# A change to a kernel

A Trainium2 kernel in raw Bass. Each change is traced through the code before it is run; then its result is given, and at the end why.

## The inputs

From the reference program:

~~~python
D_MODEL = 1024
BATCH = 1
SEQ = 256
DEPTH = 2
HEAD_DIM = 64
N_HEADS = D_MODEL // HEAD_DIM
N_HEADS_MOBA = N_HEADS // 2
N_HEADS_DIL = N_HEADS - N_HEADS_MOBA
D_MOBA = N_HEADS_MOBA * HEAD_DIM
D_DIL = N_HEADS_DIL * HEAD_DIM
D_FF = 4 * D_MODEL
MOBA_BLOCK = 256
MOBA_TOPK = 3
MOBA_Q_BLOCK = 32
DILATED_CONFIGS = ((128, 1), (512, 4), (2048, 16))
DIL_Q_BLOCK = 64
ROPE_THETA = 10000.0
NORM_EPS = 1e-6
NEG_INF = -1e30
kernel_name = "hymba_moba_dilated_hybrid"
_drawn_inputs = setup_inputs
def setup_inputs(seed: int = 0) -> dict:
    key = jax.random.key(seed)
    ks = jax.random.split(key, 10)
    f32 = jnp.float32
    return {
        "x": jax.random.normal(ks[0], (BATCH, SEQ, D_MODEL), f32),
        "attn_norm": 1.0 + 0.02 * jax.random.normal(ks[1], (DEPTH, D_MODEL), f32),
        "w_in": jax.random.normal(ks[2], (DEPTH, D_MODEL, 3 * D_MODEL), f32) * D_MODEL ** -0.5,
        "moba_out_norm": 1.0 + 0.02 * jax.random.normal(ks[3], (DEPTH, D_MOBA), f32),
        "dil_out_norm": 1.0 + 0.02 * jax.random.normal(ks[4], (DEPTH, D_DIL), f32),
        "w_out": jax.random.normal(ks[5], (DEPTH, D_MODEL, D_MODEL), f32) * (2 * D_MODEL) ** -0.5,
        "mlp_norm": 1.0 + 0.02 * jax.random.normal(ks[6], (DEPTH, D_MODEL), f32),
        "w_up": jax.random.normal(ks[7], (DEPTH, D_MODEL, D_FF), f32) * D_MODEL ** -0.5,
        "w_down": jax.random.normal(ks[8], (DEPTH, D_FF, D_MODEL), f32) * D_FF ** -0.5,
        "final_norm": 1.0 + 0.02 * jax.random.normal(ks[9], (D_MODEL,), f32),
    }
def setup_inputs(seed=0):
    import zlib
    import numpy as np
    out = dict(_drawn_inputs(seed))
    spreads = {}
    factors = {}
    for name, (base, spread) in spreads.items():
        noise = np.random.default_rng([zlib.crc32(name.encode()), seed]).standard_normal(out[name].shape)
        drawn = base * np.exp(spread * noise) if base else spread * noise
        out[name] = __import__('jax').numpy.asarray(drawn.astype(out[name].dtype))
    for name, factor in factors.items():
        out[name] = (out[name] * factor).astype(out[name].dtype)
    return out
~~~

## The kernel

This version passes the check below. Parts that the changes do not touch are left out, as marked.

~~~python
import math
import numpy as np
import concourse.bass as bass
from concourse import mybir
from contextlib import ExitStack
F32 = mybir.dt.float32
F32R = mybir.dt.float32r
BF16 = mybir.dt.bfloat16
ALU = mybir.AluOpType
ACT = mybir.ActivationFunctionType
P = 128
D_MODEL = 1024
SEQ = 256
DEPTH = 2
HEAD_DIM = 64
# ... lines 16 to 18 left out
D_SET = SET_HEADS * HEAD_DIM
D_FF = 4 * D_MODEL
SCALE = HEAD_DIM ** -0.5
DILATED_CONFIGS = ((128, 1), (512, 4), (2048, 16))
ROPE_THETA = 10000.0
NORM_EPS = 1e-6
NEG_INF = -1e30
TOK = SEQ // P
KT = D_MODEL // P
BANK = 512
CHUNK = 2048
UNIT = CHUNK // 2
RING = 4
UNITS_HELD = 2 * RING
GROUPS = 3 * D_MODEL // BANK
IN_CHUNKS = 2 * GROUPS
OUT_CHUNKS = D_MODEL * D_MODEL // (P * CHUNK)
ATT_UNITS = 2 * (IN_CHUNKS + OUT_CHUNKS)
UPS = D_FF // BANK * 2
CHUNKS = IN_CHUNKS + OUT_CHUNKS + 2 * UPS
UNITS = 2 * CHUNKS
FIRST_UP = IN_CHUNKS + OUT_CHUNKS
HI_AHEAD = 6
LO_AHEAD = 4
VISITS = CHUNKS // RING
MLP_TURNS = (UPS - 2) // 2
SPLIT_TURNS = MLP_TURNS - 1
GROUP_COLUMNS = [3, 4, 5, 0, 1, 2]
ROPE_GROUPS = {0: 0, 1: 1, 3: 2, 4: 3}
V_GROUPS = {2: 0, 5: 1}
# ... lines 49 to 58 left out
TR_X, TR_D, TR_A, TR_M, TRS = 0, 4, 6, 8, 12
ST_X, ST_D, ST_A, ST_M, STATS = 0, 1, 2, 3, 4
def hybrid_kernel(nc, x_d, w_in, w_out, w_up, w_down, final_g, gain_rows_d, ident_d, masks_d, rope_d,
                  out_d):
    ctx = ExitStack()
    with ctx:
        def sb(name, shape, dt=F32):
            return ctx.enter_context(nc.sbuf_tensor(name, [P, *shape], dt))
        def sem(name):
            return ctx.enter_context(nc.semaphore(name))
        raw = sb("raw", [RING, CHUNK])
        w_hi = sb("w_hi", [RING, CHUNK], F32R)
        w_lo = sb("w_lo", [RING, CHUNK], F32R)
        x = sb("x", [TOK, D_MODEL])
        xt_hi = sb("xt_hi", [KT, SEQ], F32R)
        xt_lo = sb("xt_lo", [KT, SEQ], F32R)
        ot_hi = sb("ot_hi", [KT, SEQ], F32R)
        ot_lo = sb("ot_lo", [KT, SEQ], F32R)
        squares = sb("squares", [TOK, D_MODEL], BF16)
        rope_a = sb("rope_a", [TOK, D_SET])
        rope_b = sb("rope_b", [TOK, D_SET])
# ... lines 80 to 83 left out
        scores = sb("scores", [2, 3 * P])
        probs = sb("probs", [2, 3 * P])
        probs_t = sb("probs_t", [2, 3 * P])
        row_max = sb("row_max", [2, TOK])
        row_bias = sb("row_bias", [2, TOK])
        row_sum = sb("row_sum", [TOK, N_HEADS])
        row_inv = sb("row_inv", [TOK, N_HEADS])
        o = sb("o", [TOK, D_SET])
        up_relu = sb("up_relu", [2 * SEQ])
        up_sq = sb("up_sq", [2 * SEQ])
        h_hi = sb("h_hi", [2, 2, SEQ], F32R)
        h_lo = sb("h_lo", [2, 2, SEQ], F32R)
        masks = sb("masks", [2, 2 * P])
# ... lines 97 to 106 stand in the diff
        rstd = sb("rstd", [STATS, TOK])
        powers = sb("powers", [2, TOK])
        banks = [ctx.enter_context(nc.psum_tensor(f"bank{n}", [P, BANK], F32)) for n in range(8)]
# ... lines 110 to 116 stand in the diff
        final_gain_loaded = sem("final_gain_loaded")
        powers_set = sem("powers_set")
        gains_turned = sem("gains_turned")
        gains_kept = sem("gains_kept")
        raw_ready = [sem(f"raw_ready{n}") for n in range(RING)]
        hi_done = sem("hi_done")
        split_done = sem("split_done")
        weights_used = sem("weights_used")
        x_updated = sem("x_updated")
        x_mid = sem("x_mid")
        x_d_added = sem("x_d_added")
        turned = sem("turned")
        turned_hi = sem("turned_hi")
        turned_lo = sem("turned_lo")
        summed = sem("summed")
        mean_done = sem("mean_done")
        rstd_done = sem("rstd_done")
        rope_scaled = sem("rope_scaled")
        gains_done = sem("gains_done")
# ... lines 136 to 141 left out
        masked = sem("masked")
        bias_done = sem("bias_done")
        exp_done = sem("exp_done")
        p_turned = sem("p_turned")
        p_copied = sem("p_copied")
# ... lines 147 to 154 stand in the diff
        h_split = sem("h_split")
        x_gained = sem("x_gained")
        final_0 = sem("final_0")
# ... lines 158 to 171 stand in the diff
            for (other, _), value in zip(others, values):
# ... lines 173 to 182 stand in the diff
                    .then_inc(raw_ready[slot], 16)
# ... lines 184 to 190 stand in the diff
                    c = IN_CHUNKS + n
                    k = 2 * ((n + 2) % OUT_CHUNKS)
                    load(l, c, c % RING, at(out_v[:, :, k:k + 2, :], l), 2)
                def load_up(l, c, i, slot):
                    src = up_v[bass.ds(l, 1), :, :, bass.ds(i * SEQ, SEQ)]
                    load(l, c, slot, src.rearrange("a p k n -> p (a k) n"), KT)
                def load_down(l, c, i, slot):
                    src = down_v[bass.ds(l, 1), :, bass.ds(i * 2, 2), :]
                    load(l, c, slot, src.rearrange("a p k n -> p (a k) n"), 2)
                load_up(l, FIRST_UP, 0, FIRST_UP % RING)
                with sp.Fori(0, MLP_TURNS) as j:
                    c = j * 4 + (FIRST_UP + 1)
# ... lines 203 to 211 left out
            for n in range(2):
                cols = slice(n * BANK, (n + 1) * BANK)
                sp.wait_ge(final_0, n + 1)
                sp.dma_start(out_d[0][0:P, cols], x[:, 0, cols]).then_inc(out_written, 16)
            sp.wait_ge(out_written, 16 * 4)
        @block.gpsimd
        def _(pool):
            pool.memset(powers[:, 0, :], -0.5).then_inc(powers_set, 1)
            pool.memset(powers[:, 1, :], -1.0).then_inc(powers_set, 1)
            def inverse_rms(l, n, width):
                wait_all(pool, (powers_set, 2), (summed, l * STATS + n + 2))
                pool.tensor_scalar(means[:, n, :], sums[:, n, :], 1.0 / width, NORM_EPS,
                                   ALU.mult, ALU.add).then_inc(mean_done, 1)
                pool.wait_ge(mean_done, l * STATS + n + 1)
                pool.tensor_tensor(rstd[:, n, :], means[:, n, :], powers[:, int(n == ST_M), :],
                                   ALU.pow).then_inc(rstd_done, 1)
            def rope_sum(l, j, t):
# ... lines 229 to 231 left out
                pool.tensor_tensor(roped[:, j % 2, t, :], rope_a[:, t, :], rope_b[:, t, :], ALU.add)\
                    .then_inc(rope_done, 1)
            with pool.Fori(0, DEPTH) as l:
                inverse_rms(l, ST_X, D_MODEL)
                wait_all(pool, (rope_loaded, 16), (rstd_done, l * STATS + ST_X + 1))
                for t in range(TOK):
                    last = pool.tensor_scalar(rope_r[:, t, :], rope_tab[:, t, :],
                                              rstd[:, ST_X, t:t + 1], None, ALU.mult)
                last.then_inc(rope_scaled, 1)
                for j in range(4):
                    for t in range(TOK):
                        rope_sum(l, j, t)
# ... lines 244 to 269 stand in the diff
                                          scale=gains[:, gain0 + k:gain0 + k + 1])
                last.then_inc(turned_hi, 1)
            def square_sums(l, n, src, width):
                act.wait_ge(summed, l * STATS + n + 1)
                for t in range(TOK):
# ... lines 275 to 286 stand in the diff
                    if s in V_AT:
                        g = V_AT[s]
                        act.wait_ge(weights_used, used(l, 4 * g + 3))
                        act.wait_ge(rstd_done, l * STATS + ST_X + 1)
                        for t in range(TOK):
                            last = act.activation(v[:, V_GROUPS[g], t, :], banks[2 * (g % 2) + t][:, :],
                                                  ACT.Copy, scale=rstd[:, ST_X, t:t + 1])
                        last.then_inc(v_done, 1)
# ... lines 295 to 305 left out
                    if s in QK_AT:
# ... lines 307 to 309 left out
                        for t in range(TOK):
                            cols = slice(0, P) if t == 0 else slice(P, 3 * P)
                            last = act.activation(probs[:, h % 2, cols], scores[:, h % 2, cols], ACT.Exp,
                                                  scale=SCALE, bias=row_bias[:, h % 2, t:t + 1],
                                                  accum_out=row_sum[:, t, h:h + 1])
                        last.then_inc(exp_done, 1)
# ... lines 316 to 319 left out
                    if s == TURN_A:
                        turned_to_hi(l, TR_A, s_banks[0], ot_hi, 4, 2 * KT)
                    if s == TAIL:
                        turned_to_hi(l, TR_A + 1, s_banks[1], ot_hi, 6, 2 * KT + 2)
                        square_sums(l, ST_A, o, D_SET)
                    if s % 2 == 0 and u < 2 * (FIRST_UP + 2):
                        hi(l, u // 2, u // 2 % RING, u % 2, visit(l, u // 2))
                for n in range(4):
                    turned_to_hi(l, TR_M + n, banks[n], xt_hi, 2 * n, KT + 2 * n)
                square_sums(l, ST_M, x, D_MODEL)
                def h_to_hi(l, i, b):
                    act.wait_ge(h_done, l * UPS + i + 1)
                    act.wait_ge(weights_used, used(l, i * 4 + (2 * (FIRST_UP - 2) + 1)))
                    act.copy(h_hi[:, b, :, :], up_sq[:, :].rearrange("p (a b) -> p a b", a=2))\
                        .then_inc(h_hi_done, 1)
                def hi_chunk(l, c, slot, seen):
                    for half in range(2):
                        hi(l, c, slot, half, seen)
                hi_chunk(l, FIRST_UP + 2, (FIRST_UP + 2) % RING, visit(l, FIRST_UP + 2))
                h_to_hi(l, 0, 0)
                for c in (FIRST_UP + 3, FIRST_UP + 4):
                    hi_chunk(l, c, c % RING, visit(l, c))
                with act.Fori(0, SPLIT_TURNS) as j:
                    for b in range(2):
                        h_to_hi(l, j * 2 + (1 + b), (1 + b) % 2)
                        for c in (FIRST_UP + 5 + 2 * b, FIRST_UP + 6 + 2 * b):
                            hi_chunk(l, j * 4 + c, c % RING, visit(l, c) + j * 16)
                h_to_hi(l, UPS - 3, 1)
                for c in (CHUNKS - 3, CHUNKS - 2):
                    hi_chunk(l, c, c % RING, visit(l, c))
                h_to_hi(l, UPS - 2, 0)
# ... lines 351 to 367 stand in the diff
                act.dma_start(out_d[0][t * P:(t + 1) * P, n * BANK:(n + 1) * BANK],
                              x[:, t, n * BANK:(n + 1) * BANK]).then_inc(out_written, 16)
        @block.vector
        def _(dve):
            dve.sem_inc(split_done, UNITS_HELD)
            dve.sem_inc(x_updated, 2 * TOK)
            def lo(l, c, slot, half):
                dve.wait_ge(hi_done, l * UNITS + c * 2 + (half + 1))
                part = slice(half * UNIT, (half + 1) * UNIT)
                dve.tensor_tensor(w_lo[:, slot, part], raw[:, slot, part],
                                  w_hi[:, slot, part].bitcast(F32), ALU.subtract).then_inc(split_done, 1)
            def turned_to_lo(l, n, bank, hi_t, lo_t, k0, gain0):
                dve.wait_ge(turned_hi, l * TRS + n + 1)
                for k in range(2):
                    last = dve.scalar_tensor_tensor(
                        out=lo_t[:, k0 + k, :], in0=bank[:, k * SEQ:(k + 1) * SEQ],
                        scalar=gains[:, gain0 + k:gain0 + k + 1], in1=hi_t[:, k0 + k, :].bitcast(F32),
                        op0=ALU.mult, op1=ALU.subtract)
                last.then_inc(turned_lo, 1)
            def add_to_x(bank, t, n, stat, done):
                part = x[:, t, n * BANK:(n + 1) * BANK]
                dve.scalar_tensor_tensor(out=part, in0=bank[:, :], scalar=rstd[:, stat, t:t + 1], in1=part,
                                         op0=ALU.mult, op1=ALU.add).then_inc(done, 1)
            def rope_products(l, g, t):
                j = ROPE_GROUPS[g]
                dve.wait_ge(weights_used, used(l, 4 * g + 3))
# ... lines 394 to 396 left out
                bank = banks[2 * (g % 2) + t]
                cos, sin, neg = (rope_r[:, t, n * HALF:(n + 1) * HALF] for n in range(3))
                def wide(table, n):
                    return table.unsqueeze(1).broadcast_to([P, n, HALF])
                halves = bank[:, :].rearrange("p (a c) -> p a c", c=HALF)
                dve.tensor_tensor(rope_a[:, t, :].rearrange("p (a c) -> p a c", c=HALF), halves,
                                  wide(cos, 2 * SET_HEADS), ALU.mult)
                b = rope_b[:, t, :].rearrange("p (a c) -> p a c", c=HALF)
                dve.tensor_tensor(b[:, 0::2, :], halves[:, 1::2, :], wide(neg, SET_HEADS), ALU.mult)
# ... lines 406 to 425 stand in the diff
                        four = O_AT[s]
                        heads = slice(4 * four, 4 * four + 4)
                        dve.wait_ge(pv_done, l * N_HEADS + 4 * four + 4 + 2)
                        dve.reciprocal(row_inv[:, :, heads], row_sum[:, :, heads]).then_inc(inv_done, 1)
                        dve.wait_ge(inv_done, l * 4 + four + 1)
                        if four == 2:
                            dve.wait_ge(summed, l * STATS + ST_D + 2)
                        cols = four % 2 * 4 * HEAD_DIM
                        for t in range(TOK):
                            last = dve.tensor_tensor(
                                o[:, t, cols:cols + 4 * HEAD_DIM].rearrange("p (h d) -> p h d", h=4),
                                o_bank[:, t * 4 * HEAD_DIM:(t + 1) * 4 * HEAD_DIM].rearrange("p (h d) -> p h d", h=4),
                                row_inv[:, t, heads].unsqueeze(2).broadcast_to([P, 4, HEAD_DIM]), ALU.mult)
                        last.then_inc(o_done, 1)
                    if s in QK_AT:
# ... lines 441 to 444 left out
                        bank = s_banks[h % 2]
                        dve.tensor_tensor_reduce(out=scores[:, h % 2, 0:P], in0=bank[:, 0:P], in1=m[:, P:2 * P],
                                                 scale=1.0, scalar=-3.0e38, op0=ALU.add, op1=ALU.max,
                                                 accum_out=row_max[:, h % 2, 0:1])
                        dve.tensor_tensor_reduce(out=scores[:, h % 2, P:3 * P], in0=bank[:, P:3 * P], in1=m,
                                                 scale=1.0, scalar=-3.0e38, op0=ALU.add, op1=ALU.max,
                                                 accum_out=row_max[:, h % 2, 1:2]).then_inc(masked, 1)
# ... lines 452 to 457 left out
                    if s == TURN_D:
                        for n in range(2):
                            turned_to_lo(l, TR_D + n, s_banks[n], ot_hi, ot_lo, 2 * n, 2 * KT + 4 + 2 * n)
                    if s == TURN_A:
                        turned_to_lo(l, TR_A, s_banks[0], ot_hi, ot_lo, 4, 2 * KT)
                    if s == TAIL:
                        turned_to_lo(l, TR_A + 1, s_banks[1], ot_hi, ot_lo, 6, 2 * KT + 2)
                    if s in X_AT:
                        n, t = divmod(X_AT[s], TOK)
                        if X_AT[s] == 0:
# ... lines 468 to 489 stand in the diff
                    dve.wait_ge(h_hi_done, l * UPS + i + 1)
                    dve.tensor_tensor(h_lo[:, b, :, :], up_sq[:, :].rearrange("p (a b) -> p a b", a=2),
                                      h_hi[:, b, :, :].bitcast(F32), ALU.subtract).then_inc(h_split, 1)
# ... lines 493 to 505 stand in the diff
                        c = FIRST_UP + 5 + 2 * b
                        slice_and_split(l, j * 2 + (1 + b), (1 + b) % 2, j * 4 + (c - 4), j * 4 + c, c % RING)
                        lo_chunk(l, j * 4 + (c + 1), (c + 1) % RING)
# ... lines 509 to 541 stand in the diff
            pe.sem_inc(qk_turned, 4)
            pe.sem_inc(p_turned, 2)
            pe.sem_inc(pv_done, 2)
            pe.wait_ge(gains_loaded, 32)
# ... lines 546 to 552 stand in the diff
                pe.matmul(out, s_hi, m_hi, start=first, stop=False)
                pe.matmul(out, s_hi, m_lo, start=False, stop=False)
                return pe.matmul(out, s_lo, m_hi, start=False, stop=last)
            def turn(l, n, bank, src, k0):
                for k in range(2):
                    for t in range(TOK):
                        last = pe.transpose(bank[:, k * SEQ + t * P:k * SEQ + (t + 1) * P],
                                            src[:, t, (k0 + k) * P:(k0 + k + 1) * P], ident[:, :])
                last.then_inc(turned, 1)
            def project_in(l, s):
# ... lines 563 to 565 left out
                cols = slice((k % 4) * BANK, (k % 4 + 1) * BANK)
                if s % 2 == 0:
                    unit_ready(l, c, u % 2)
                if g == 0 and k % 2 == 0:
                    pe.wait_ge(turned_lo, l * TRS + TR_X + k // 2 + 1)
# ... lines 571 to 574 left out
                for t in range(TOK):
                    tok = slice(t * P, (t + 1) * P)
                    last = three(banks[2 * (g % 2) + t][:, :], xt_hi[:, k, tok], xt_lo[:, k, tok],
                                 w_hi[:, c % RING, cols], w_lo[:, c % RING, cols], k == 0, k == KT - 1)
                    if t == TOK - 1 and s % 2 == 1:
                        last.then_inc(weights_used, 1)
            def project_out(l, acc, k, u, t, n, first, last):
                c = u // 2
                cols = slice((u % 2) * UNIT + n * BANK, (u % 2) * UNIT + (n + 1) * BANK)
# ... lines 584 to 586 left out
            def attention(l, s):
                if s in QKT_AT:
# ... lines 589 to 593 left out
                    for k in range(2):
                        for t in range(TOK):
                            f = 2 * (n % 2) + k
                            last = pe.transpose(t_bank[:, k * SEQ + t * P:k * SEQ + (t + 1) * P],
                                                roped[:, j % 2, t, f * P:(f + 1) * P], ident[:, :])
                    last.then_inc(qk_turned, 1)
                if s in PT_AT:
# ... lines 601 to 604 left out
                    for n in range(3):
                        last = pe.transpose(t_bank[:, n * P:(n + 1) * P], probs[:, h % 2, n * P:(n + 1) * P],
                                            ident[:, :])
                    last.then_inc(p_turned, 1)
                if s in PV_AT:
# ... lines 610 to 615 left out
                    cols = slice(hh * HEAD_DIM, (hh + 1) * HEAD_DIM)
# ... lines 617 to 623 left out
                if s in QK_AT:
# ... lines 625 to 629 left out
                    if h == SET_HEADS:
                        pe.wait_ge(turned_lo, l * TRS + TR_D + 2)
                    if hh >= 2:
                        pe.wait_ge(masked, l * N_HEADS + h - 1)
                    bank = s_banks[h % 2]
                    pe.matmul(bank[:, 0:P], q_t[rows, hh // 2, 0:P], k_t[rows, hh // 2, 0:P],
                              start=True, stop=True)
                    pe.matmul(bank[:, P:3 * P], q_t[rows, hh // 2, P:2 * P], k_t[rows, hh // 2, :],
                              start=True, stop=True).then_inc(scored, 1)
                if s == TURN_D:
                    pe.wait_ge(o_done, l * 4 + 2)
                    pe.wait_ge(masked, l * N_HEADS + SET_HEADS)
                    for n in range(2):
                        turn(l, TR_D + n, s_banks[n], o, 2 * n)
                if s == TURN_A:
# ... lines 645 to 677 stand in the diff
                    for t in range(TOK):
                        for n in range(2):
                            cols = slice(j * UNIT + n * BANK, j * UNIT + (n + 1) * BANK)
                            tok = slice(t * P, (t + 1) * P)
                            mm = three(acc_d[t][n][:, :], h_hi[:, b, j, tok], h_lo[:, b, j, tok],
# ... lines 683 to 693 stand in the diff
                for u in range(2 * IN_CHUNKS, 2 * IN_CHUNKS + 4, 2):
                    k0 = u - 2 * IN_CHUNKS
                    for t in range(TOK):
                        for k in range(k0, k0 + 2):
                            if t == 0:
                                unit_ready(l, u // 2, k - k0)
                                if k % 2 == 0:
                                    pe.wait_ge(turned_lo, l * TRS + TR_D + k // 2 + 1)
                            elif k == 0:
                                pe.wait_ge(v_done, l * 2 + 2)
                            for n in range(2):
                                mm = project_out(l, acc_d, k, u + k - k0, t, n, k == 0, k == 3)
                            if t == TOK - 1:
                                mm.then_inc(weights_used, 1)
# ... lines 708 to 711 left out
                pe.wait_ge(turned_lo, l * TRS + TR_A + 1)
# ... lines 713 to 717 left out
                turn(l, TR_A + 1, s_banks[1], o, 2)
                for n in (1, 0):
                    if n == 0:
                        pe.wait_ge(turned_lo, l * TRS + TR_A + 2)
                    for k in range(2):
                        mm = project_out(l, acc_a, 4 + k, u0 + k, 1, n, k == 0, False)
                        if n == 0:
# ... lines 725 to 749 stand in the diff
    ident = np.eye(P, dtype=np.float32)
    inv = (1.0 / ROPE_THETA ** (np.arange(0, HEAD_DIM, 2, dtype=np.float64) / HEAD_DIM)).astype(np.float32)
    ang = (np.arange(SEQ, dtype=np.float32)[:, None] * inv[None, :]).astype(np.float64)
    rope = np.concatenate([np.cos(ang), np.sin(ang), -np.sin(ang)], axis=1).astype(np.float32)
    rope = np.ascontiguousarray(rope.reshape(TOK, P, 3 * HALF).transpose(1, 0, 2))
# ... lines 755 to 761 left out
def kernel(**inputs):
    import numpy as _np
    import concourse.bacc as _bacc
    from concourse import mybir as _mybir
    from concourse.bass_utils import run_bass_kernel_spmd as _run
# ... lines 767 to 773 stand in the diff
            for n, a in arrays.items()]
    args.append(nc.dram_tensor("out", (1, SEQ, D_MODEL), _mybir.dt.float32, kind="ExternalOutput").ap())
    hybrid_kernel(nc, *args)
    r = _run(nc, [arrays], core_ids=[0])
    return r.results[0]["out"]
~~~

## The check

Each version is built for the chip and then run in the instruction-level simulator with its race detector on. The run must end, and the outputs must be finite and agree with the reference within bounds. A version can fail by a data race, a semaphore race, a deadlock, NaN or inf, wrong values, a read of memory that it has not written, or a refusal by the build. The simulator fills memory that was never written with NaN and refuses most reads of bytes that still belong to an earlier tile.

## Change 1, to the kernel above

~~~diff
--- before.py
+++ after.py
@@ -97,10 +97,11 @@
         ident = sb("ident", [P])
         rope_tab = sb("rope_tab", [TOK, 3 * HALF])
         rope_r = sb("rope_r", [TOK, 3 * HALF])
-        n_gains = DEPTH * (2 * KT + 2 * 4)
+        layer_gains = 2 * KT + 2 * 4
+        n_gains = DEPTH * layer_gains
         gain_rows = ctx.enter_context(nc.sbuf_tensor("gain_rows", [n_gains, P], F32))
-        gains_all = sb("gains_all", [n_gains])
-        gains = sb("gains", [2 * KT + 2 * 4])
+        gains_all = sb("gains_all", [n_gains + layer_gains])
+        gains = sb("gains", [layer_gains])
         final_gain = sb("final_gain", [D_MODEL])
         sums = sb("sums", [STATS, TOK])
         means = sb("means", [STATS, TOK])
@@ -110,7 +111,8 @@
         s_banks, t_bank, o_bank = banks[4:6], banks[6], banks[7]
         acc_d = [[banks[2 * t + n] for n in range(2)] for t in range(TOK)]
         acc_a = [[banks[4], banks[6]], [banks[5], banks[7]]]
-        x_loaded = sem("x_loaded")
+        up_0 = [banks[4], banks[6]]
+        x_loaded = [sem(f"x_loaded{n}") for n in range(2)]
         masks_loaded = sem("masks_loaded")
         gains_loaded = sem("gains_loaded")
         rope_loaded = sem("rope_loaded")
@@ -147,8 +149,8 @@
         pv_done = sem("pv_done")
         inv_done = sem("inv_done")
         o_done = sem("o_done")
-        acc_a_half = sem("acc_a_half")
-        acc_mlp_half = sem("acc_mlp_half")
+        acc_a_done = sem("acc_a_done")
+        acc_mlp_done = sem("acc_mlp_done")
         relu_done = sem("relu_done")
         h_done = sem("h_done")
         h_hi_done = sem("h_hi_done")
@@ -158,14 +160,16 @@
         final_1 = sem("final_1")
         out_written = sem("out_written")
         block = ctx.enter_context(nc.Block())
+        x_v = x_d[0].rearrange("(t p) n -> p t n", p=P)
         in_v = w_in.rearrange("l (k p) n -> l p k n", p=P)
         out_v = w_out.rearrange("l (k p) n -> l p k n", p=P)
         up_v = w_up.rearrange("l (k p) n -> l p k n", p=P)
         down_v = w_down.rearrange("l (k p) n -> l p k n", p=P)
         def used(l, u):
             return l * UNITS + u + (1 + UNITS_HELD)
-        def visit(l, c):
-            return l * (16 * VISITS) + 16 * (c // RING + 1)
+        def visit(l, c, half=1):
+            extra = int(c % RING == 0)
+            return l * (16 * (VISITS + extra)) + 16 * (c // RING + 1 + extra * int(c > 0 or half == 1))
         def wait_all(eng, constant, *others):
             values = [eng.compute_val(value) for _, value in others]
             eng.wait_ge(*constant)
@@ -173,10 +177,8 @@
                 eng.wait_ge(other, value)
         @block.sync
         def _(sp):
-            x_v = x_d[0].rearrange("(t p) n -> t p n", p=P)
             sp.dma_start(ident[:, :], ident_d).then_inc(gains_loaded, 16)
-            for t in range(TOK):
-                sp.dma_start(x[:, t, :], x_v[t]).then_inc(x_loaded, 16)
+            sp.dma_start(x[:, :, 0:BANK], x_v[:, :, 0:BANK]).then_inc(x_loaded[0], 16)
             def load(l, c, slot, src, k):
                 wait_all(sp, (split_done, UNITS_HELD), (split_done, l * UNITS + c * 2 + 2))
                 sp.dma_start(raw[:, slot, :].rearrange("p (k n) -> p k n", k=k), src)\
@@ -184,7 +186,13 @@
             def at(view, l):
                 return view[bass.ds(l, 1)].rearrange("a p k n -> p (a k) n")
             with sp.Fori(0, DEPTH) as l:
-                for c in range(IN_CHUNKS):
+                cols = GROUP_COLUMNS[0] * BANK
+                wait_all(sp, (split_done, UNITS_HELD), (split_done, l * UNITS + 2))
+                for half in range(2):
+                    sp.dma_start(raw[:, 0, half * UNIT:(half + 1) * UNIT].rearrange("p (k n) -> p k n", k=2),
+                                 at(in_v[:, :, 2 * half:2 * half + 2, cols:cols + BANK], l))\
+                        .then_inc(raw_ready[0], 16)
+                for c in range(1, IN_CHUNKS):
                     cols = GROUP_COLUMNS[c // 2] * BANK
                     load(l, c, c % RING, at(in_v[:, :, 4 * (c % 2):4 * (c % 2) + 4, cols:cols + BANK], l), 4)
                 for n in range(OUT_CHUNKS):
@@ -244,26 +252,31 @@
                 inverse_rms(l, ST_D, D_SET)
                 inverse_rms(l, ST_A, D_SET)
                 inverse_rms(l, ST_M, D_MODEL)
-            pool.wait_ge(mean_done, DEPTH * STATS + 1)
-            pool.tensor_tensor(rstd[:, ST_X, :], means[:, ST_X, :], powers[:, 0, :], ALU.pow)\
-                .then_inc(rstd_done, 1)
+            for t in range(TOK):
+                pool.wait_ge(mean_done, DEPTH * STATS + t + 1)
+                pool.tensor_tensor(rstd[:, ST_X, t:t + 1], means[:, ST_X, t:t + 1], powers[:, 0, t:t + 1],
+                                   ALU.pow).then_inc(rstd_done, 1)
         @block.scalar
         def _(act):
             act.dma_start(gain_rows[:, :], gain_rows_d).then_inc(gains_loaded, 16)
+            act.wait_ge(powers_set, 2)
+            act.activation(squares[:, 0, 0:TOK], powers[:, 0, :], ACT.Copy).then_inc(summed, 1)
+            act.dma_start(x[:, :, BANK:2 * BANK], x_v[:, :, BANK:2 * BANK]).then_inc(x_loaded[1], 16)
+            act.wait_ge(raw_ready[0], 16)
             act.dma_start(rope_tab[:, :, :], rope_d).then_inc(rope_loaded, 16)
             act.dma_start(masks[:, :, :], masks_d).then_inc(masks_loaded, 16)
             act.sem_inc(qk_copied, 1)
             act.sem_inc(p_copied, 1)
             act.sem_inc(exp_done, 2)
-            def hi(l, c, slot, half, seen):
-                if half == 0:
+            def hi(l, c, slot, half, seen, alone=False):
+                if half == 0 or alone:
                     act.wait_ge(raw_ready[slot], seen)
                 act.wait_ge(weights_used, l * UNITS + c * 2 + (half + 1))
                 part = slice(half * UNIT, (half + 1) * UNIT)
                 act.copy(w_hi[:, slot, part], raw[:, slot, part]).then_inc(hi_done, 1)
             def turned_to_hi(l, n, bank, dst, k0, gain0):
                 act.wait_ge(turned, l * TRS + n + 1)
-                if n == 0:
+                if n == TR_X:
                     act.wait_ge(gains_done, l + 1)
                 for k in range(2):
                     last = act.activation(dst[:, k0 + k, :], bank[:, k * SEQ:(k + 1) * SEQ], ACT.Copy,
@@ -275,12 +288,12 @@
                     last = act.activation(squares[:, t, 0:width], src[:, t, :], ACT.Square,
                                           accum_out=sums[:, n, t:t + 1])
                 last.then_inc(summed, 1)
-            act.sem_inc(summed, 1)
             with act.Fori(0, DEPTH) as l:
                 for u in range(HI_AHEAD):
-                    if u < 4:
-                        turned_to_hi(l, TR_X + u, banks[4 + u], xt_hi, 2 * u, 2 * u)
-                    hi(l, u // 2, u // 2 % RING, u % 2, visit(l, u // 2))
+                    hi(l, u // 2, u // 2 % RING, u % 2, visit(l, u // 2, u % 2), u < 2)
+                    if u < 2:
+                        for n in (2 * u, 2 * u + 1):
+                            turned_to_hi(l, TR_X + n, banks[4 + n], xt_hi, 2 * n, 2 * n)
                 square_sums(l, ST_X, x, D_MODEL)
                 for s in range(2 * ATT_UNITS):
                     u = s // 2 + HI_AHEAD
@@ -351,17 +364,16 @@
                 hi_chunk(l, CHUNKS - 1, (CHUNKS - 1) % RING, visit(l, CHUNKS - 1))
                 h_to_hi(l, UPS - 1, 1)
             for n in range(2):
-                act.wait_ge(x_updated, 2 * TOK * DEPTH + 2 * (n + 1))
-                act.wait_ge(summed, DEPTH * STATS + n + 1)
                 for t in range(TOK):
-                    last = act.activation(squares[:, t, n * BANK:(n + 1) * BANK],
-                                          x[:, t, n * BANK:(n + 1) * BANK], ACT.Square,
-                                          scale=D_MODEL ** -0.5, accum_out=sums[:, n, t:t + 1])
-                last.then_inc(summed, 1)
+                    act.wait_ge(x_updated, 2 * TOK * DEPTH + 2 * n + t + 1)
+                    act.wait_ge(summed, DEPTH * STATS + 2 * n + t + 1)
+                    act.activation(squares[:, t, n * BANK:(n + 1) * BANK],
+                                   x[:, t, n * BANK:(n + 1) * BANK], ACT.Square,
+                                   scale=D_MODEL ** -0.5, accum_out=sums[:, n, t:t + 1]).then_inc(summed, 1)
             t = 1
-            act.wait_ge(rstd_done, DEPTH * STATS + 1)
-            act.wait_ge(x_gained, 2)
+            act.wait_ge(rstd_done, DEPTH * STATS + 2)
             for n in range(2):
+                act.wait_ge(x_gained, n + 1)
                 act.activation(x[:, t, n * BANK:(n + 1) * BANK], (rope_a, rope_b)[n][:, t, :], ACT.Copy,
                                scale=rstd[:, ST_X, t:t + 1]).then_inc(final_1, 1)
                 act.wait_ge(final_1, n + 1)
@@ -406,20 +418,17 @@
                 dve.tensor_tensor(b[:, 1::2, :], halves[:, 0::2, :], wide(sin, SET_HEADS), ALU.mult)\
                     .then_inc(rope_terms, 1)
             dve.wait_ge(gains_turned, 1)
-            dve.tensor_copy(gains_all[:, :], banks[0][:, 0:n_gains]).then_inc(gains_kept, 1)
-            dve.wait_ge(gains_kept, 1)
+            dve.tensor_copy(gains[:, :], banks[0][:, 0:layer_gains]).then_inc(gains_done, 1)
+            dve.tensor_copy(gains_all[:, 0:n_gains], banks[0][:, 0:n_gains])
+            dve.tensor_copy(gains_all[:, n_gains:n_gains + layer_gains], banks[0][:, 0:layer_gains])\
+                .then_inc(gains_kept, 1)
             with dve.Fori(0, DEPTH) as l:
-                at = 0
-                to = 0
-                for n in (KT, KT, 4, 4):
-                    last = dve.tensor_copy(gains[:, to:to + n], gains_all[:, bass.ds(l * n + at, n)])
-                    at += DEPTH * n
-                    to += n
-                last.then_inc(gains_done, 1)
                 dve.wait_ge(gains_done, l + 1)
-                for n in range(4):
-                    turned_to_lo(l, TR_X + n, banks[4 + n], xt_hi, xt_lo, 2 * n, 2 * n)
-                    lo(l, n // 2, n // 2 % RING, n % 2)
+                for u in range(LO_AHEAD):
+                    lo(l, u // 2, u // 2 % RING, u % 2)
+                    if u < 2:
+                        for n in (2 * u, 2 * u + 1):
+                            turned_to_lo(l, TR_X + n, banks[4 + n], xt_hi, xt_lo, 2 * n, 2 * n)
                 for s in range(2 * ATT_UNITS):
                     u = s // 2 + LO_AHEAD
                     if s in O_AT:
@@ -468,22 +477,29 @@
                             dve.wait_ge(weights_used, used(l, 2 * IN_CHUNKS + 3))
                             dve.wait_ge(rstd_done, l * STATS + ST_D + 1)
                         add_to_x(acc_d[t][n], t, n, ST_D, x_d_added)
-                    if s % 2 == 1:
+                    if s % 2 == 1 and u < 2 * (FIRST_UP + 1):
                         lo(l, u // 2, u // 2 % RING, u % 2)
                 dve.wait_ge(rstd_done, l * STATS + ST_A + 1)
                 dve.wait_ge(x_d_added, l * 4 + 4)
                 for n in range(2):
-                    if n == 0:
-                        dve.wait_ge(acc_a_half, l + 1)
-                    else:
-                        dve.wait_ge(weights_used, used(l, ATT_UNITS - 1))
                     for t in range(TOK):
+                        if (n, t) == (1, 1):
+                            turned_to_lo(l, TR_M, banks[0], xt_hi, xt_lo, 0, KT)
+                        dve.wait_ge(acc_a_done, l * 4 + 2 * n + t + 1)
                         add_to_x(acc_a[t][n], t, n, ST_A, x_mid)
-                for n in range(4):
+                for n in range(1, 4):
                     turned_to_lo(l, TR_M + n, banks[n], xt_hi, xt_lo, 2 * n, KT + 2 * n)
-                def square_relu(l, i, bank, c):
+                dve.wait_ge(gains_kept, 1)
+                dve.wait_ge(turned_lo, (l + 1) * TRS)
+                dve.tensor_copy(gains[:, :], gains_all[:, bass.ds((l + 1) * layer_gains, layer_gains)])\
+                    .then_inc(gains_done, 1)
+                def square_relu(l, i, tiles, c):
                     dve.wait_ge(weights_used, used(l, c * 2 + 1))
-                    dve.tensor_scalar(up_relu[:, :], bank[:, :], 0.0, None, ALU.max).then_inc(relu_done, 1)
+                    at = 0
+                    for tile in tiles:
+                        last = dve.tensor_scalar(up_relu[:, at:at + tile.shape[1]], tile, 0.0, None, ALU.max)
+                        at += tile.shape[1]
+                    last.then_inc(relu_done, 1)
                     dve.wait_ge(relu_done, l * UPS + i + 1)
                     dve.tensor_tensor(up_sq[:, :], up_relu[:, :], up_relu[:, :], ALU.mult).then_inc(h_done, 1)
                 def h_to_lo(l, i, b):
@@ -493,13 +509,15 @@
                 def lo_chunk(l, c, slot):
                     for half in range(2):
                         lo(l, c, slot, half)
-                def slice_and_split(l, i, b, c_up, c, slot):
-                    square_relu(l, i, banks[4 + b], c_up)
+                def slice_and_split(l, i, b, c_up, c, slot, tiles=None):
+                    square_relu(l, i, tiles or [banks[4 + b][:, :]], c_up)
                     lo(l, c, slot, 0)
                     h_to_lo(l, i, b)
                     lo(l, c, slot, 1)
-                lo_chunk(l, FIRST_UP + 2, (FIRST_UP + 2) % RING)
-                slice_and_split(l, 0, 0, FIRST_UP, FIRST_UP + 3, (FIRST_UP + 3) % RING)
+                for c in (FIRST_UP + 1, FIRST_UP + 2):
+                    lo_chunk(l, c, c % RING)
+                slice_and_split(l, 0, 0, FIRST_UP, FIRST_UP + 3, (FIRST_UP + 3) % RING,
+                                [tile[:, 0:SEQ] for tile in up_0])
                 lo_chunk(l, FIRST_UP + 4, (FIRST_UP + 4) % RING)
                 with dve.Fori(0, SPLIT_TURNS) as j:
                     for b in range(2):
@@ -509,33 +527,36 @@
                 slice_and_split(l, UPS - 3, 1, CHUNKS - 7, CHUNKS - 3, (CHUNKS - 3) % RING)
                 lo_chunk(l, CHUNKS - 2, (CHUNKS - 2) % RING)
                 slice_and_split(l, UPS - 2, 0, CHUNKS - 5, CHUNKS - 1, (CHUNKS - 1) % RING)
-                square_relu(l, UPS - 1, banks[5], CHUNKS - 3)
+                square_relu(l, UPS - 1, [banks[5][:, :]], CHUNKS - 3)
                 h_to_lo(l, UPS - 1, 1)
                 dve.wait_ge(rstd_done, l * STATS + ST_M + 1)
                 for n in range(2):
-                    if n == 0:
-                        dve.wait_ge(acc_mlp_half, l + 1)
-                    else:
-                        dve.wait_ge(weights_used, used(l, UNITS - 1))
                     for t in range(TOK):
+                        dve.wait_ge(acc_mlp_done, l * 4 + 2 * n + t + 1)
                         add_to_x(acc_d[t][n], t, n, ST_M, x_updated)
             dve.wait_ge(final_gain_loaded, 16)
             dve.wait_ge(x_updated, 2 * TOK * (DEPTH + 1))
-            for n in range(2):
+            def final_mean(t):
+                dve.wait_ge(summed, DEPTH * STATS + TOK + t + 2)
+                dve.scalar_tensor_tensor(out=means[:, ST_X, t:t + 1], in0=sums[:, 0, t:t + 1], scalar=NORM_EPS,
+                                         in1=sums[:, 1, t:t + 1], op0=ALU.add, op1=ALU.add)\
+                    .then_inc(mean_done, 1)
+            def gain_only(n):
                 cols = slice(n * BANK, (n + 1) * BANK)
-                dve.tensor_tensor((rope_a, rope_b)[n][:, :, :], x[:, :, cols],
-                                         final_gain[:, cols].unsqueeze(1).broadcast_to([P, TOK, BANK]),
-                                         ALU.mult).then_inc(x_gained, 1)
-                if n == 0:
-                    dve.wait_ge(summed, DEPTH * STATS + 3)
-                    dve.scalar_tensor_tensor(out=means[:, ST_X, :], in0=sums[:, 0, :], scalar=NORM_EPS,
-                                             in1=sums[:, 1, :], op0=ALU.add, op1=ALU.add).then_inc(mean_done, 1)
-            t = 0
-            dve.wait_ge(rstd_done, DEPTH * STATS + 1)
-            dve.wait_ge(x_gained, 2)
-            for n in range(2):
-                dve.tensor_scalar(x[:, t, n * BANK:(n + 1) * BANK], (rope_a, rope_b)[n][:, t, :],
-                                  rstd[:, ST_X, t:t + 1], None, ALU.mult).then_inc(final_0, 1)
+                dve.tensor_tensor((rope_a, rope_b)[n][:, 1, :], x[:, 1, cols], final_gain[:, cols], ALU.mult)\
+                    .then_inc(x_gained, 1)
+            def gain_and_norm(n):
+                cols = slice(n * BANK, (n + 1) * BANK)
+                dve.wait_ge(rstd_done, DEPTH * STATS + 1)
+                dve.scalar_tensor_tensor(out=x[:, 0, cols], in0=x[:, 0, cols], scalar=rstd[:, ST_X, 0:1],
+                                         in1=final_gain[:, cols], op0=ALU.mult, op1=ALU.mult)\
+                    .then_inc(final_0, 1)
+            final_mean(0)
+            gain_only(0)
+            final_mean(1)
+            gain_and_norm(0)
+            gain_only(1)
+            gain_and_norm(1)
         @block.tensor
         def _(pe):
             pe.sem_inc(weights_used, UNITS_HELD)
@@ -546,7 +567,7 @@
             pe.transpose(banks[0][:, 0:n_gains], gain_rows[:, :], ident[0:n_gains, 0:n_gains])\
                 .then_inc(gains_turned, 1)
             pe.wait_ge(gains_kept, 1)
-            pe.wait_ge(x_loaded, 16 * TOK)
+            pe.wait_ge(x_loaded[0], 16)
             def unit_ready(l, c, half):
                 pe.wait_ge(split_done, l * UNITS + c * 2 + (half + 1 + UNITS_HELD))
             def three(out, s_hi, s_lo, m_hi, m_lo, first, last):
@@ -645,33 +666,32 @@
                     pe.wait_ge(o_done, l * 4 + 3)
                     pe.wait_ge(masked, l * N_HEADS + N_HEADS)
                     turn(l, TR_A, s_banks[0], o, 0)
-            def up(l, i, c, slot, bank):
+            def up_tile(l, c, slot, out, f, k):
+                if f == 0 and k % 4 == 0:
+                    unit_ready(l, c, k // 4)
+                cols = slice(k * SEQ + f * P, k * SEQ + (f + 1) * P)
+                last = three(out, w_hi[:, slot, cols], w_lo[:, slot, cols],
+                             xt_hi[:, k, :], xt_lo[:, k, :], k == 0, k == KT - 1)
+                if f == 1 and k % 4 == 3:
+                    last.then_inc(weights_used, 1)
+            def up(l, c, slot, bank):
                 for f in range(2):
                     for k in range(KT):
-                        if f == 0 and k % 4 == 0:
-                            unit_ready(l, c, k // 4)
-                        if i is None and f == 0 and k % 2 == 0:
-                            pe.wait_ge(turned_lo, l * TRS + TR_M + k // 2 + 1)
-                        cols = slice(k * SEQ + f * P, k * SEQ + (f + 1) * P)
-                        last = three(bank[:, f * SEQ:(f + 1) * SEQ], w_hi[:, slot, cols], w_lo[:, slot, cols],
-                                     xt_hi[:, k, :], xt_lo[:, k, :], k == 0, k == KT - 1)
-                        if f == 1 and k % 4 == 3:
-                            last.then_inc(weights_used, 1)
+                        up_tile(l, c, slot, bank[:, f * SEQ:(f + 1) * SEQ], f, k)
             def down(l, i, c, slot, b, first=False, last=False):
                 pe.wait_ge(h_split, l * UPS + i + 1)
                 if last:
                     unit_ready(l, c, 1)
                     for n in range(2):
-                        for j in range(2):
-                            for t in range(TOK):
+                        for t in range(TOK):
+                            for j in range(2):
                                 cols = slice(j * UNIT + n * BANK, j * UNIT + (n + 1) * BANK)
                                 tok = slice(t * P, (t + 1) * P)
                                 mm = three(acc_d[t][n][:, :], h_hi[:, b, j, tok], h_lo[:, b, j, tok],
                                            w_hi[:, slot, cols], w_lo[:, slot, cols], False, j == 1)
-                            if n == 1:
-                                mm.then_inc(weights_used, 1)
-                        if n == 0:
-                            mm.then_inc(acc_mlp_half, 1)
+                            mm.then_inc(acc_mlp_done, 1)
+                    pe.wait_ge(acc_mlp_done, l * 4 + 4)
+                    pe.sem_inc(weights_used, 2)
                     return
                 for j in range(2):
                     unit_ready(l, c, j)
@@ -683,11 +703,11 @@
                                        w_hi[:, slot, cols], w_lo[:, slot, cols], first and j == 0, False)
                     mm.then_inc(weights_used, 1)
             with pe.Fori(0, DEPTH) as l:
-                for n in range(4):
-                    if n % 2 == 0:
-                        pe.wait_ge(x_updated, l * 4 + n + 2)
-                    turn(l, TR_X + n, banks[4 + n], x, 2 * n)
                 for s in range(4 * IN_CHUNKS):
+                    if s in (0, 2):
+                        wait_all(pe, (x_loaded[s // 2], 16), (x_updated, l * 4 + s + 2))
+                        for n in (s, s + 1):
+                            turn(l, TR_X + n, banks[4 + n], x, 2 * n)
                     project_in(l, s)
                     attention(l, s)
                 pe.wait_ge(rope_terms, l * 8 + 8)
@@ -725,25 +745,32 @@
                             mm.then_inc(weights_used, 1)
                 unit_ready(l, u0 // 2 + 1, 1)
                 for n in range(2):
-                    for k in range(2, 4):
-                        for t in range(TOK):
+                    for t in range(TOK):
+                        if (n, t) == (1, 1):
+                            pe.wait_ge(x_mid, l * 4 + 2)
+                            for m in range(2):
+                                turn(l, TR_M + m, banks[m], x, 2 * m)
+                        for k in range(2, 4):
                             mm = project_out(l, acc_a, 4 + k, u0 + k, t, n, False, k == 3)
-                        if n == 1:
-                            mm.then_inc(weights_used, 1)
-                    if n == 0:
-                        mm.then_inc(acc_a_half, 1)
-                for n in range(4):
-                    if n % 2 == 0:
-                        pe.wait_ge(x_mid, l * 4 + n + 2)
-                    turn(l, TR_M + n, banks[n], x, 2 * n)
-                up(l, None, FIRST_UP, FIRST_UP % RING, banks[4])
-                up(l, 1, FIRST_UP + 1, 1, banks[5])
+                        mm.then_inc(acc_a_done, 1)
+                pe.wait_ge(acc_a_done, l * 4 + 4)
+                pe.sem_inc(weights_used, 2)
+                for m in range(4):
+                    pe.wait_ge(turned_lo, l * TRS + TR_M + m + 1)
+                    for f in range(2):
+                        for k in (2 * m, 2 * m + 1):
+                            up_tile(l, FIRST_UP, FIRST_UP % RING, up_0[f][:, 0:SEQ], f, k)
+                    if m == 0:
+                        pe.wait_ge(x_mid, l * 4 + 4)
+                        for n in (2, 3):
+                            turn(l, TR_M + n, banks[n], x, 2 * n)
+                up(l, FIRST_UP + 1, 1, banks[5])
                 down(l, 0, FIRST_UP + 2, 2, 0, first=True)
                 with pe.Fori(0, MLP_TURNS) as j:
                     c = j * 4 + (FIRST_UP + 3)
-                    up(l, 0, c, 3, banks[4])
+                    up(l, c, 3, banks[4])
                     down(l, j * 2 + 1, c + 1, 0, 1)
-                    up(l, 0, c + 2, 1, banks[5])
+                    up(l, c + 2, 1, banks[5])
                     down(l, j * 2 + 2, c + 3, 2, 0)
                 down(l, UPS - 1, CHUNKS - 1, (CHUNKS - 1) % RING, 1, last=True)
 def shape_constants():
@@ -767,7 +794,7 @@
     nc = _bacc.Bacc("TRN2", target_bir_lowering=False, num_devices=1)
     arrays = {f"in_{name}": _np.ascontiguousarray(inputs[name]) for name in _INS}
     arrays["in_gain_rows"] = _np.concatenate(
-        [_np.asarray(inputs[name]).reshape(-1, P)
+        [_np.asarray(inputs[name])[l].reshape(-1, P) for l in range(DEPTH)
          for name in ("attn_norm", "mlp_norm", "moba_out_norm", "dil_out_norm")])
     arrays |= dict(zip(("c_ident", "c_masks", "c_rope"), shape_constants()))
     args = [nc.dram_tensor(n, a.shape, _mybir.dt.from_np(a.dtype), kind="ExternalInput").ap()
~~~

### Trace

1. Hunks in order:
 - `gains_all` grows to 72 columns; `gains` stays at 24.
 - `up_0` = banks 4 and 6. `x_loaded` becomes two semaphores. `acc_a_done` and `acc_mlp_done` replace the half semaphores.
 - `visit` gains an `extra` for slot 0. The sync queue loads half of `x`, and chunk 0 as two DMAs on `raw_ready[0]`.
 - Pool does the last `rstd` per `t`.
 - Scalar: real first increment of `summed`, the other half of `x`, a wait before rope and masks, `hi(..., alone)`, reordered turns, final squares per (n, t).
 - Vector: gains copies, reordered `lo` and `turned_to_lo`, adds per (n, t), `square_relu` over tiles, new tail.
 - Tensor: turns at s = 0 and 2, `up_tile`, new increments, early TR_M turns.
 - Host: gain rows layer-major.

2. Gains. The host comprehension has `l` outer and name inner, so each layer gives 8+8+4+4 = 24 rows in the order that offsets 0, KT, 2*KT and 2*KT+4 expect. Layer 0 comes straight from bank 0. At l=0 the reload reads 24..47. At l=1 it reads 48..71, filled by the second `gains_all` copy. Does the reload overwrite values still in use? `dve.wait_ge(turned_lo, (l + 1) * TRS)` waits for all 12 turns, and each `turned_lo` follows its `turned_hi`, so both readers are done. `gains_kept` orders the read of `gains_all`. `gains_done` becomes l+2, as the next trip's l+1 wait needs.

3. `summed`. The Copy waits `powers_set` 2, reads written bytes, and makes `summed` 1. ST_X waits 1 at l=0; after two layers the value is 9. The final squares wait 9, 10, 11, 12 and end at 13. `final_mean(0)` waits 12, after (0,0), (0,1) and (1,0), so both its sums exist; `final_mean(1)` waits 13. `mean_done` then goes 9, 10, and `rstd_done` 9, 10.

4. Tail writes to `x`. Can `gain_and_norm(0)` overwrite x[:, 0] before scalar has squared it? It waits `rstd_done` 9, hence `mean_done` 9, hence `summed` 12, which covers both t=0 squares. Scalar overwrites x[:, 1, 0:512] after `x_gained` 1 and `rstd_done` 10, and vector's remaining `gain_only(1)` reads only columns 512 onward. The output DMA waits `final_0` n+1. No conflict is found here.

5. Layer 1 entry. `x_updated` starts at 4. PE at l=1, s=0 waits 6, so columns 0..511 of both t are updated; s=2 waits 8. Group 0 writes banks 0 and 1, and bank 1 is `acc_d[0][1]`, read by the third add. Is that add finished? Before k=0, PE waits `turned_lo` 12+1, which vector issues on a later compute instruction, after all four layer-0 adds. In addition, `turned_hi` for that turn is waited first. The transposes use banks 4 to 7, whose earlier readers precede `h_split`.

6. Reordered prologue. Scalar: hi0, turns 0 and 1, hi1, turns 2 and 3, hi2 to hi5. Vector: lo0, turns 0 and 1, lo1, turns 2 and 3, lo2, lo3. PE needs turn 0 and unit 0 for s=0, and issues turns 2 and 3 only after s=1, whose k=1 is in unit 0. Nothing on scalar or vector before them needs turns 2 or 3, so no cycle forms.

7. Middle part. `acc_a_done` goes 1 to 4 in (n, t) order, matching the vector waits. At (1,1) PE waits `x_mid` 2, given by the two n=0 adds, which need only counts 1 and 2. It transposes columns 0..511 into banks 0 and 1. Vector adds (1,0) from bank 6 and handles TR_M before waiting for 4, while PE writes bank 7. Scalar reaches TR_M after `hi` up to unit 35, needing unit 27 used, so delaying units 30 and 31 does not block it. No deadlock.

8. `up_tile` for FIRST_UP=16. It starts bank 4 after `turned_lo` TR_M+1, behind the adds from banks 4 and 6. f=0 and f=1 accumulate in separate banks, so their start flags do not clear each other. `unit_ready` comes at k=0 and k=4, `weights_used` at k=3 and k=7. Turns 2 and 3 wait `x_mid` 4. The first slice reads 2 × 256 columns, filling `up_relu`. Chunk 17's `lo` moved after the loop, but its PE reader still waits `split_done`.

9. The last `down` increments `acc_mlp_done` in (n, t) order. PE waits for 4 before `sem_inc(weights_used, 2)`, so the matmuls are complete when weights are released. The same pattern holds for `acc_a_done`.

10. Chunk 0. CHUNKS=48 and VISITS=12; slot 0 gets 13 DMAs per layer. visit(0,0,0)=16, visit(0,0,1)=32, visit(0,4)=48 and visit(1,0,0)=208+16=224: the totals agree. But `for half in range(2)` issues both DMAs with no wait between them, each with `.then_inc(raw_ready[0], 16)`. Scalar's `hi` for half 0 waits for 16 only and then copies `raw[:, 0, 0:1024]`. Does 16 mean that half 0 has landed?

11. Each DMA contributes its 16 as separate completions from up to 16 engines. The Trainium skill's DMA page says completion is not FIFO per issuing engine, and that with two DMAs in flight on one semaphore the later one's early completions can fill the earlier one's count. So, for example, 10 increments from half 0 and 6 from half 1 meet the wait while part of half 0 is still in flight. One queue does not close this. The count of 16 can be met by different increments.

12. Does another line close it? `act.wait_ge(raw_ready[0], 16)` before the rope DMA has the same ambiguous threshold. `weights_used` and `split_done` concern earlier slot users. Half 1's wait of 32 comes after `hi(0)`. At l=1 the value 224 has the same defect. The former code had one load per slot in flight, on four separate semaphores; `gains_loaded` and `out_written` are waited only at full totals, and the new `x_loaded` is split in two. Only chunk 0 shares with a partial wait.

13. Ranking: the ambiguous `raw_ready[0]` wait is met first, at the start of layer 0, before any product. A consequent read of `raw` beside a landing DMA would be the same fault seen as a data race, but the defect lies in the semaphore. All else traced is ordered and counts correctly. The forecast is a semaphore race; the uncertainty is whether the detector treats two DMAs of one queue as ordered.

Verdict before the run: it fails with a semaphore race (chance of passing: 42 in 100).

### Result

The version failed with a semaphore race.

~~~text
SemaphoreRace: Activation (I-437) waits for semaphore $109 raw_ready0 >= 16, which can be met by SP (I-71) (incremented it to 16) and also by SP (I-76) (incremented it to 32): on hardware the wait may pass after either.
~~~

## Trying a fix

Steps 10 to 12 found this: SP's I-71 and I-76 are chunk 0's two loads, both on `raw_ready0`, and Activation's I-437 waits for 16. The threshold also stands before the rope DMA. Each half needs its own semaphore, in both layers.

~~~diff
--- before.py
+++ after.py
@@ -122,4 +122,5 @@
         gains_kept = sem("gains_kept")
         raw_ready = [sem(f"raw_ready{n}") for n in range(RING)]
+        raw_first = sem("raw_first")
         hi_done = sem("hi_done")
         split_done = sem("split_done")
@@ -168,7 +169,6 @@
         def used(l, u):
             return l * UNITS + u + (1 + UNITS_HELD)
-        def visit(l, c, half=1):
-            extra = int(c % RING == 0)
-            return l * (16 * (VISITS + extra)) + 16 * (c // RING + 1 + extra * int(c > 0 or half == 1))
+        def visit(l, c):
+            return l * (16 * VISITS) + 16 * (c // RING + 1)
         def wait_all(eng, constant, *others):
             values = [eng.compute_val(value) for _, value in others]
@@ -192,5 +192,5 @@
                     sp.dma_start(raw[:, 0, half * UNIT:(half + 1) * UNIT].rearrange("p (k n) -> p k n", k=2),
                                  at(in_v[:, :, 2 * half:2 * half + 2, cols:cols + BANK], l))\
-                        .then_inc(raw_ready[0], 16)
+                        .then_inc((raw_first, raw_ready[0])[half], 16)
                 for c in range(1, IN_CHUNKS):
                     cols = GROUP_COLUMNS[c // 2] * BANK
@@ -263,5 +263,5 @@
             act.activation(squares[:, 0, 0:TOK], powers[:, 0, :], ACT.Copy).then_inc(summed, 1)
             act.dma_start(x[:, :, BANK:2 * BANK], x_v[:, :, BANK:2 * BANK]).then_inc(x_loaded[1], 16)
-            act.wait_ge(raw_ready[0], 16)
+            act.wait_ge(raw_first, 16)
             act.dma_start(rope_tab[:, :, :], rope_d).then_inc(rope_loaded, 16)
             act.dma_start(masks[:, :, :], masks_d).then_inc(masks_loaded, 16)
@@ -269,6 +269,8 @@
             act.sem_inc(p_copied, 1)
             act.sem_inc(exp_done, 2)
-            def hi(l, c, slot, half, seen, alone=False):
-                if half == 0 or alone:
+            def hi(l, c, slot, half, seen, ready=None):
+                if ready is not None:
+                    act.wait_ge(ready, seen)
+                elif half == 0:
                     act.wait_ge(raw_ready[slot], seen)
                 act.wait_ge(weights_used, l * UNITS + c * 2 + (half + 1))
@@ -291,5 +293,8 @@
             with act.Fori(0, DEPTH) as l:
                 for u in range(HI_AHEAD):
-                    hi(l, u // 2, u // 2 % RING, u % 2, visit(l, u // 2, u % 2), u < 2)
+                    if u == 0:
+                        hi(l, 0, 0, 0, l * 16 + 16, raw_first)
+                    else:
+                        hi(l, u // 2, u // 2 % RING, u % 2, visit(l, u // 2), raw_ready[0] if u == 1 else None)
                     if u < 2:
                         for n in (2 * u, 2 * u + 1):
~~~

Half 0 alone raises `raw_first` to 16 and 32; half 1 joins the later slot 0 loads on `raw_ready[0]`, 12 per layer, so the old `visit` counts fit again. Each next increment follows `split_done`, hence `hi` and its wait. One more semaphore is the only resource cost. The remaining risk is a second fault hidden by this early stop, in the reordered PSUM turns or the released weights; the trace found none, so a pass is likely. Chance of passing: 82 in 100.

The patched version passed the check.

The run confirms that nothing else in change 1 fails this check; the version was not run on a chip. The patch cures the fault: each wait now asks for the full total of the loads that can be in flight on its semaphore. It keeps what the split was for: half 0 can still be converted before half 1 lands. The two waits were mended together, so neither is tested alone. That I-71 and I-76 are chunk 0's loads is an inference from the code. The message does not say which of the two waits for 16 is I-437: it may be the one before the rope DMA, which comes first in program order and delays the rope and mask loads, or the one in `hi`, which guards the copy of half 0.

## Why change 1 failed

The Trainium skill's DMA page gives the deciding rule: a DMA's 16 arrives as separate engine completions, DMAs on one queue need not finish in order, and another DMA in flight can fill the count.

Before the change, one load at a time was in flight per slot, and the next load on its semaphore came behind a `split_done` wait.

On a chip, `act.copy` may read `raw[:, 0, 0:UNIT]` before it has all landed (not run on a chip).

The trace in hindsight. The forecast was right. Steps 10 to 12 decided it, and their thresholds hold when recounted.

The result settles the doubt in step 13 for this case: for a wait for 16 on their shared semaphore, the checker does not treat the increments of these two DMAs of one queue as ordered. The patched version leaves the gains, turn, accumulator and tail changes of steps 2 to 9 in place, and it passed, so under this checker they hold; that settles nothing about the chip. Steps 5 to 7 lean partly on left-out lines of `project_in` and the vector loop. The trace named no second fault, and the run showed none.

To carry over. When one load is split into several DMAs, check whether any wait asks for less than the total of all that can be in flight on their shared semaphore; order on one queue does not make the partial count mean the first DMA.
